# A change to a kernel

A Trainium2 kernel in raw Bass. Each change is traced through the code before it is run; then its result is given, and at the end why.

## The inputs

From the reference program:

~~~python
D_MODEL = 1024
BATCH = 1
SEQ = 256
DEPTH = 1
RET_HEADS = 8
RET_DK = 64
RET_DV = 128
DN_HEADS = 8
DN_DK = 128
DN_DV = 128
CHUNK = 128
SHORT_CONV = 4
FFN_CONV = 3
D_FF = 2816
ROPE_BASE = 10000.0
EPS = 1e-6
GN_EPS = 1e-5
RET_QK = RET_HEADS * RET_DK
RET_V = RET_HEADS * RET_DV
DN_QK = DN_HEADS * DN_DK
DN_V = DN_HEADS * DN_DV
SPLITS = (RET_QK, RET_QK, RET_V, RET_V, DN_QK, DN_QK, DN_V, DN_V, DN_HEADS, DN_HEADS, D_MODEL, D_MODEL)
D_IN = sum(SPLITS)
DN_CONV_CH = 2 * DN_QK + DN_V
DEPTH_2 = 2
N_META = 16
N_MIXERS = 2
EXPAND = 2
D_INNER = EXPAND * D_MODEL
RMS_EPS = 1e-6
N_RWKV_LAYERS = (DEPTH_2 + 1) // 2
N_MLA_LAYERS = DEPTH_2 // 2
RWKV_HEAD = 64
RWKV_HEADS = D_INNER // RWKV_HEAD
DECAY_LORA = 64
AAA_LORA = 64
RWKV_WIDTHS = (D_INNER, D_INNER, D_INNER, D_INNER, DECAY_LORA, AAA_LORA)
N_LERP = len(RWKV_WIDTHS)
RWKV_IN = sum(RWKV_WIDTHS)
GN_EPS_2 = 64e-5
MLA_HEADS = 16
QK_NOPE = 128
QK_ROPE = 64
V_HEAD = 128
Q_LORA = 512
KV_LORA = 256
Q_BLOCK = 128
def setup_inputs(seed=0):
    out = dict(first_inputs(seed))
    for name, value in second_inputs(seed + 1).items():
        if name != "x":
            out[name + "_2"] = value
    return out
def setup_inputs(seed=0):
    import zlib
    import numpy as np
    out = dict(_drawn_inputs(seed))
    spreads = {}
    factors = {'ffn_conv_b': 3.617,
     'rwkv_k_k_2': 3.21,
     'rwkv_ln_w_2': 2.977,
     'mla_q_norm_2': 5.043,
     'mla_kv_norm_2': 3.786,
     'rwkv_ln_b_2': 3.705}
    for name, (base, spread) in spreads.items():
        noise = np.random.default_rng([zlib.crc32(name.encode()), seed]).standard_normal(out[name].shape)
        drawn = base * np.exp(spread * noise) if base else spread * noise
        out[name] = __import__('jax').numpy.asarray(drawn.astype(out[name].dtype))
    for name, factor in factors.items():
        out[name] = (out[name] * factor).astype(out[name].dtype)
    return out
~~~

## The kernel

This version passes the check below. Parts that the changes do not touch are left out, as marked.

~~~python
from contextlib import ExitStack
import numpy as np
# ... lines 3 to 8 stand in the diff
P = 128
D = 1024
DT = D // P
T1 = 256
META = 16
T2 = T1 + META
H1 = 8
CH = 128
DFF = 2816
FT = DFF // P
RH = 32
RN = 64
PAIRS = RH // 2
RCH = [(0, META), (META, CH), (META + CH, CH)]
INNER = 2048
IT = INNER // P
AH = 16
LEVELS = 7
EPS = 1e-6
GN_EPS = 1e-5
GN_EPS_2 = 64e-5
# ... lines 30 to 36 stand in the diff
O_RQ, O_RK, O_RV, O_RG, O_DQ, O_DK, O_DV, O_DZ, O_DB, O_DA, O_GR, O_GD = OFF[:12]
RW_G, RW_WLO = 3 * INNER, 4 * INNER
MLA_CKV, MLA_ROPE, MLA_G = 512, 768, 832
def weight_order():
    def tile(w, k, m, off=0):
        return (w, k * P, [(off + m * P, P)])
    def outs(w, off, ms, kt):
        return [tile(w, k, m, off) for m in ms for k in range(kt)]
    def wide(w, k, off):
# ... lines 46 to 57 left out
    for m in range(FT):
        order += outs("w_up", 0, [m], DT) + outs("w_up", DFF, [m], DT)
    order += outs("w_down", 0, range(8), FT)
# ... lines 61 to 85 left out
assert sum(FILL.values()) == sum(RW_OUTS), sum(FILL.values())
def fill_end(p, slot):
    names = list(FILL)
    n = RW_AHEAD + sum(RW_OUTS) * p + sum(FILL[x] for x in names[:names.index(slot) + 1])
    return min(n, sum(RW_OUTS) * PAIRS)
def outs_at(n):
    q, r = divmod(n, sum(RW_OUTS))
    return 8 * q + sum(1 for i in range(8) if sum(RW_OUTS[:i + 1]) <= r)
# ... lines 94 to 98 left out
assert sum(DN_FILL.values()) == DN_BLOCKS, sum(DN_FILL.values())
def dn_fill_end(g, slot):
    names = list(DN_FILL)
    return DN_BLOCKS * g + sum(DN_FILL[x] for x in names[:names.index(slot) + 1])
NBLOCKS = len(weight_order())
NCHUNKS = -(-NBLOCKS // CB)
# ... lines 105 to 114 left out
def constants():
    f = np.float32
    i, j = np.arange(P)[None, :], np.arange(P)[:, None]
    out = {"ident": np.eye(P), "ones": np.ones((P, P))}
    out["eps"] = np.broadcast_to(np.array([EPS, GN_EPS, GN_EPS_2]), (P, 3))
    out["mean128"] = np.full((P, P), 1 / 128)
    out["center128"] = np.eye(P) - 1 / 128
# ... lines 122 to 124 left out
    out["center64"] = np.eye(P) - half / 64
# ... lines 126 to 128 left out
    lv = np.zeros((LEVELS, P, P))
# ... lines 130 to 133 left out
    sel = np.zeros((P, H1, P))
# ... lines 135 to 137 left out
    for name, n in (("mask_rw", P), ("mask_rw0", META)):
        m = np.zeros((P, 4, n))
# ... lines 140 to 144 left out
    out["reset"] = np.broadcast_to(~np.isin(np.arange(T2), starts) * 1.0, (P, T2))
    inv = (f(10000.0) ** (-np.arange(0, 64, 2, dtype=f) / f(64))).astype(f)
    lane = np.arange(P) % 64
    ang = (np.arange(T2, dtype=f)[None, :] * inv[lane % 32][:, None]).astype(f).astype(np.float64)
    sign = np.where(lane < 32, -1.0, 1.0)[:, None]
    out["cos"], out["sin"] = np.cos(ang), np.sin(ang) * sign
    neg = -3.0e38
    m = np.zeros((P, 384))
    m[:, 0:128] = np.where(j >= i, 0, neg)
    m[:, 256:384] = m[:, 0:128]
    out["amask"] = m
    m = np.zeros((P, T2))
    m[:META, 256:] = np.where(j >= i, 0, neg)[:META, :META]
    out["amask2"] = m
    return out
def decay_table():
    g = 1.0 - 2.0 ** (-5.0 - np.arange(H1, dtype=np.float32))
    lg = np.log(g.astype(np.float64))
    d = np.arange(T1)[None, :] - np.arange(P)[:, None]
    t = np.where(d >= 0, np.exp(lg[:, None, None] * np.maximum(d, 0)), 0) * 0.125
    return t.transpose(1, 0, 2).reshape(P, -1).astype(np.float32)
CONST = constants()
COFF, _at = {}, 0
for _name, _v in CONST.items():
    COFF[_name] = _at
    _at += _v.shape[1]
NCONST = _at
def build(nc, xT, metaT, wstream, vecs, consts, decays, wdbda, wlora, outT):
    ctx = ExitStack()
    with ctx:
        def sb(name, shape):
            return ctx.enter_context(nc.sbuf_tensor(name, shape, F32))
        sems = {}
        def S(name):
            if name not in sems:
                sems[name] = ctx.enter_context(nc.semaphore(name))
            return sems[name]
        loaded = [S(f"weights_loaded{i}") for i in range(SLOTS)]
        ring = sb("ring", [P, SLOTS * CB * P])
        h = sb("h", [P, DT, T2])
        u = sb("u", [P, DT, T2])
        vec = sb("vec", [P, NVEC])
        con = sb("con", [P, NCONST])
# ... lines 188 to 194 stand in the diff
            assert at + n <= ARENA, (at, n)
            v = arena[:, at:at + n]
            if len(dims) == 2:
                v = v.rearrange("p (a b) -> p a b", a=dims[0])
            elif len(dims) == 3:
                v = v.rearrange("p (a b c) -> p a b c", a=dims[0], b=dims[1])
            elif len(dims) == 4:
                v = v.rearrange("p (a b c d) -> p a b c d", a=dims[0], b=dims[1], c=dims[2])
            taken[0] = at + n
# ... lines 204 to 219 left out
        base = 6216 + 6144 + 2048
        Em = area(base, 4, P)
# ... lines 222 to 225 left out
        Ud = area(base + 5 * 512, 4, P)
        Yd = [area(taken[0], 4, P), area(26200, 4, P)]
        rn2b = area(26712, 512)
        vb = area(base + 7 * 512, 4, P)
# ... lines 230 to 232 left out
        kdec = area(taken[0], 2, P)
        eg = area(taken[0], 2, P)
        qd = area(taken[0], 2, P)
        w1T = area(6216 + 6144 + 2048 * 4, 2, P)
        vn0 = area(taken[0], 2, P)
        S1 = area(taken[0], 2, P)
        vn1 = Em[:, 0:2, :]
        up = area(0, 4, T1 + 2)
# ... lines 241 to 246 stand in the diff
        yo = area(8704, PAIRS, T2)
        cs, dd, Wc, kk2, sdk, kp = [area(13056 + i * T2, T2) for i in range(6)]
        Wi, Wp, tk, kkn = cs, dd, kk2, sdk
        bonv = area(14688, 3, T2)
        lo = area(taken[0], T2)
        gin = area(taken[0], 2, 5, T2)
        gate = area(taken[0], 3, T2)
        wl = area(taken[0], INNER)
# ... lines 255 to 263 left out
        def four(flat, at):
            return flat[:, at:at + 4 * P].rearrange("p (a b) -> p a b", a=4)
# ... lines 266 to 292 left out
        bank = [ctx.enter_context(nc.psum_tensor(f"bank{i}", [P, 512], F32)) for i in range(8)]
        def C(name, n=P, rows_=P):
            return con[0:rows_, COFF[name]:COFF[name] + n]
        def V(name, t, rows_=P):
            return vec[0:rows_, VOFF[name] + t:VOFF[name] + t + 1]
        def eps_col(i):
            return con[:, COFF["eps"] + i:COFF["eps"] + i + 1]
        levels = con[:, COFF["levels"]:COFF["levels"] + LEVELS * P].rearrange("p (l n) -> p l n", l=LEVELS)
        sel = con[:, COFF["sel"]:COFF["sel"] + H1 * P].rearrange("p (l n) -> p l n", l=H1)
        def parts(ap, l, odd):
            return ap.rearrange("p m (b e s) -> p m b e s", e=2, s=1 << l)[:, :, :, odd, :]
        def packed(ap, l):
            return ap.rearrange("p (m b s) -> p m b s", m=4, s=1 << l)
        def over(ap, n):
            r, c = ap.shape
            return ap.unsqueeze(1).to_broadcast([r, n, c])
        block = ctx.enter_context(nc.Block())
        outputs = gemm_sizes()
# ... lines 311 to 317 stand in the diff
            first = COFF["mean128"]
# ... lines 319 to 325 stand in the diff
                if c == 1:
                    sp.dma_start(con[:, first:], consts[:, first:]).then_inc(S("con_loaded"), 16)
                    sp.dma_start(decay, decays.rearrange("p (a b) -> p a b", a=8)).then_inc(S("decay_loaded"), 16)
                    sp.dma_start(wdb, wdbda.rearrange("p (a b) -> p a b", a=8)).then_inc(S("wdb_loaded"), 16)
            for half in range(2):
                sp.wait_ge(S("h_tile"), 32 + 4 * (half + 1))
                sp.dma_start(outT[:, 4 * half:4 * half + 4, :], h[:, 4 * half:4 * half + 4, META:]).then_inc(S("out_stored"), 16)
            sp.wait_ge(S("out_stored"), 32)
        @block.tensor
        def _(pe):
            blk = [0]
            pn = [0]
            seen = [-1]
            def weights(width=1):
                b = blk[0]
                c = b // CB
                if c > seen[0]:
                    seen[0] = c
                    pe.wait_ge(loaded[c % SLOTS], 16 * (c // SLOTS + 1))
                at = (b % (CB * SLOTS)) * P
                blk[0] += width
                return ring[:, at:at + width * P]
            def free_bank():
                if pn[0] >= 2:
                    pe.wait_ge(S("proj_taken"), pn[0] - 1)
                b = bank[pn[0] % 2]
                pn[0] += 1
                return b
            def project(rhs, kt, T, signal=None, base=0):
                b = free_bank()
                for k in range(kt):
                    if signal is not None:
                        pe.wait_ge(S(signal), base + k + 1)
                    ins = nc.tensor.matmul(b[:, 0:T], weights(), rhs(k), start=k == 0, stop=k == kt - 1)
                ins.then_inc(S("proj_done"), 1)
            def project_tokens(lhs, kt, spans):
                b0 = blk[0]
                for t, (a, n) in enumerate(spans):
                    blk[0] = b0
                    b = free_bank()
                    for k in range(kt):
                        ins = nc.tensor.matmul(b[0:n, :], lhs(k)[:, a:a + n], weights(4), start=k == 0, stop=k == kt - 1)
                    ins.then_inc(S("proj_done"), 1)
            squares = [0]
            def sum_tile(t, nt, T, slot=0):
                squares[0] += 1
                pe.wait_ge(S("norm_sq"), squares[0])
                ins = nc.tensor.matmul(bank[2][:, 0:T], C("ones"), sq[:, slot + t, 0:T], start=t == 0, stop=t == nt - 1)
                if t == nt - 1:
                    ins.then_inc(S("norm_sum"), 1)
            def norm(nt, T, slot=0):
                for t in range(nt):
                    sum_tile(t, nt, T, slot)
            def project_and_sum(rhs, kt, T):
                for m in range(DT + 2):
                    if m < DT:
                        project(rhs, kt, T)
                    if m >= 2:
                        sum_tile(m - 2, DT, T)
            pe.wait_ge(S("con_first"), 16)
            norm(DT, T1)
            uT = lambda k: u[:, k, 0:T1]
            for m in range(8):
                project(uT, DT, T1, None if m else "u_tile")
            for _g in range(2):
                project_tokens(uT, DT, [(0, P), (P, P)])
            for _m in range(24):
                project(uT, DT, T1)
            pe.wait_ge(S("wdb_loaded"), 16)
            for j in range(2):
                for k in range(DT):
                    ins = nc.tensor.matmul(bank[2][0:8, j * T1:(j + 1) * T1], wdb[:, k, 8 * j:8 * j + 8], uT(k),
                                           start=k == 0, stop=k == DT - 1)
            ins.then_inc(S("dbda_done"), 1)
            for _m in range(8):
                project(uT, DT, T1)
# ... lines 402 to 408 left out
            def ret_scores(hd):
                r = slice(64 * (hd % 2), 64 * (hd % 2) + 64)
# ... lines 411 to 435 left out
            for n in range(8):
                pe.wait_ge(S("l2_sq"), n + 1)
                nc.tensor.matmul(bank[3][:, :], C("ones"), sq2, start=True, stop=True).then_inc(S("l2_sum"), 1)
                project(uT, DT, T1)
# ... lines 440 to 446 left out
            def dn_fill(upto):
                while dn_filled[0] < upto:
                    j, k = divmod(dn_filled[0], DT)
                    if k == 0:
                        if j == 16:
                            pe.wait_ge(S("ret_gated"), 1)
                        dn_current[0] = free_bank()
                    x = u[:, k, 0:T1] if j < 16 else ro[:, k, :]
                    ins = nc.tensor.matmul(dn_current[0][:, 0:T1], weights(), x, start=k == 0, stop=k == DT - 1)
                    if k == DT - 1:
                        ins.then_inc(S("proj_done"), 1)
                    dn_filled[0] += 1
            pe.wait_ge(S("l2_done"), 8)
            for g in range(4):
# ... lines 461 to 470 left out
                for i, hd in enumerate(hs):
                    for c in range(2):
                        m, t = 2 * i + c, slice(c * CH, (c + 1) * CH)
# ... lines 474 to 522 left out
                    ins = nc.tensor.matmul(bank[5][:, i * T1 + P:(i + 1) * T1], vn1[:, i, :], attn[:, 2 * i + 1, :],
                                           start=False, stop=True)
                ins.then_inc(S("dn_o"), 1)
                dn_fill(dn_fill_end(g, "o"))
                pe.wait_ge(S("dn_o_sq"), g + 1)
                nc.tensor.matmul(bank[6][:, :], C("mean128"), sq2, start=True, stop=True).then_inc(S("dn_var"), 1)
                dn_fill(dn_fill_end(g, "var"))
            pe.wait_ge(S("dn_gated"), 1)
            for _m in range(8):
# ... lines 532 to 541 stand in the diff
            wb = []
            for k in range(DT):
                wb.append(weights())
                for j in range(2):
                    ins = nc.tensor.matmul(b[64 * j:64 * j + 64, 0:T2], wb[k][:, 64 * j:64 * j + 64], xs_wa[:, j, k, :],
                                           start=k == 0, stop=k == DT - 1)
            ins.then_inc(S("proj_done"), 1)
            filled = [0]
            current = [None]
            def fill(upto):
                while filled[0] < upto:
                    q, k = divmod(filled[0], sum(RW_OUTS))
                    j = 0
                    while k >= RW_OUTS[j]:
                        k -= RW_OUTS[j]
                        j += 1
                    if k == 0:
# ... lines 559 to 566 left out
                        current[0] = free_bank()
                    b = current[0]
                    if j in (R_W, R_A):
                        r = slice(64 * (j - R_W), 64 * (j - R_W) + 64)
                        ins = nc.tensor.matmul(b[:, 0:T2], wl[r, q * P:(q + 1) * P], lo[r, :], start=True, stop=True)
                    elif j in (R_KK, R_BONUS):
# ... lines 573 to 576 left out
                    if k == RW_OUTS[j] - 1:
                        ins.then_inc(S("proj_done"), 1)
                    filled[0] += 1
            def grams(p, c):
                t0, n = RCH[c]
                t = slice(t0, t0 + n)
                banks = ((5, 6), (2, 3), (4, 7))[c]
                for i in range(2):
                    for j in range(2):
                        r = slice(64 * j, 64 * j + 64)
# ... lines 587 to 598 left out
            def chain_z(p, c):
                t0, n = RCH[c]
                t = slice(t0, t0 + n)
# ... lines 602 to 604 left out
                for j in range(2):
                    f = slice(64 * j, 64 * j + 64)
# ... lines 607 to 611 left out
            def chain_sa(p, c):
                n = RCH[c][1]
                pe.wait_ge(S("rw_z_taken"), 3 * p + c + 1)
                for j in range(2):
                    f = slice(64 * j, 64 * j + 64)
# ... lines 617 to 619 left out
            def chain_y(p, c):
                t0, n = RCH[c]
                t = slice(t0, t0 + n)
# ... lines 623 to 627 left out
                for j in range(2):
                    f = slice(64 * j, 64 * j + 64)
# ... lines 630 to 711 left out
            project_and_sum(lambda k: yo[:, k, :], IT, T2)
            norm(DT, T2)
            u2 = lambda k: u[:, k, :]
            for m in range(2 + 1):
                project(u2, DT, T2, None if m else "u_tile", 2 * DT)
            norm(2, T2)
            for _m in range(4):
                project(u2, DT, T2)
# ... lines 720 to 726 left out
            def project_q(hd):
                if hd % 2 == 0:
                    project(lambda k: cqn[:, k, :], 4, T2)
                    raw = pn[0]
                project(lambda k: cqn[:, k, :], 4, T2)
# ... lines 732 to 735 left out
            def project_k(hd):
                project(lambda k: ckvn[:, k, :], 2, T2)
                in_ready[hd] = pn[0]
            def scores(hd):
                q, k = hin[:, hd % 2, 0, :], hin[:, hd % 2, 1, :]
                r = slice(64 * (hd % 2), 64 * (hd % 2) + 64)
# ... lines 742 to 761 left out
            def values(hd):
# ... lines 763 to 766 left out
                v = slice(hd * P, (hd + 1) * P)
# ... lines 768 to 774 left out
            project(u2, DT, T2)
            pe.wait_ge(S("kr_ready"), 1)
            for hd in range(AH):
# ... lines 778 to 784 left out
                if hd + 1 < AH:
                    project_k(hd + 1)
                    project(u2, DT, T2)
# ... lines 788 to 790 left out
            project_and_sum(lambda k: om[:, k, :], IT, T2)
            assert blk[0] == NBLOCKS
        @block.scalar
        def _(act):
# ... lines 795 to 800 left out
            def take(out, func=ACT.Copy, rows_=slice(0, P), n=T1, **kw):
                i = taken_n[0]
                taken_n[0] += 1
                act.wait_ge(S("proj_done"), i + 1)
# ... lines 805 to 807 left out
                nc.scalar.activation(sq[:, slot, 0:T], src, ACT.Square).then_inc(S("norm_sq"), 1)
            def norm_root(T, width):
                norm_n[0] += 1
                act.wait_ge(S("norm_sum"), norm_n[0])
                nc.scalar.activation(sd[:, 0:T], bank[2][:, 0:T], ACT.Sqrt, bias=eps_col(0), scale=1.0 / width)\
                    .then_inc(S("norm_sd"), 1)
            def norm_of_h(base, T):
                for t in range(DT):
                    if base is not None:
# ... lines 817 to 825 stand in the diff
                        norm_square(h[:, b - 1, META:], b - 1, T1)
                norm_root(T1, D)
            def take_and_square(out, slot):
                i = taken_n[0]
                taken_n[0] += 1
                act.wait_ge(S("proj_done"), i + 1)
                norm_square(bank[i % 2][:, 0:T2], slot, T2)
                nc.scalar.activation(out, bank[i % 2][:, 0:T2], ACT.Copy).then_inc(S("proj_taken"), 1)
            act.dma_start(h[:, :, 0:META], metaT).then_inc(S("x_loaded"), 16)
            act.wait_ge(S("x_loaded"), 32)
            act.wait_ge(S("con_first"), 16)
# ... lines 837 to 861 left out
            for hd in range(H1):
                act.wait_ge(S("ret_out"), hd + 1)
                nc.scalar.activation(ro[:, hd, :], bank[5 + hd % 2][:, 0:T1], ACT.Copy).then_inc(S("ret_out_taken"), 1)
# ... lines 865 to 887 left out
            nc.scalar.activation(cols, bank[3][:, 0:48], ACT.Copy).then_inc(S("cols_taken"), 1)
            dn_took = [0]
            def dn_take(upto):
                while (dn_took[0] + 1) * DT <= upto:
# ... lines 892 to 894 left out
            for g in range(4):
# ... lines 896 to 904 left out
                for i in range(2):
                    hd = 2 * g + i
                    for c in range(2):
                        m = 2 * i + c
                        nc.scalar.activation(vb[:, m, :], bank[6][:, m * P:(m + 1) * P], ACT.Copy, scale=cols[:, 8 * c + hd:8 * c + hd + 1])
                    nc.scalar.activation(kdec[:, i, :], bank[7][:, 2 * i * P:(2 * i + 1) * P], ACT.Copy, scale=cols[:, 32 + hd:33 + hd])
                    ins = nc.scalar.activation(kbg[:, i, :], bank[7][:, (2 * i + 1) * P:(2 * i + 2) * P], ACT.Copy,
# ... lines 912 to 914 left out
                for l in range(1, LEVELS):
                    act.wait_ge(S("dn_t"), 6 * g + l)
                    nc.scalar.activation(packed(Td.rearrange("p a b -> p (a b)"), l), parts(bank[3][:, :].rearrange("p (a b) -> p a b", a=4), l, 0),
                                         ACT.Copy).then_inc(S("dn_t_taken"), 1)
                    act.wait_ge(S("dn_y"), 6 * g + l)
                    act.wait_ge(S("dn_y_zero"), 6 * g + l)
                    nc.scalar.activation(parts(Yd[l % 2], l, 0), packed(bank[2][:, 0:256], l), ACT.Copy).then_inc(S("dn_y_taken"), 1)
                    dn_take(dn_fill_end(g, f"delta{l}"))
                act.wait_ge(S("dn_wv"), g + 1)
                nc.scalar.activation(w1T, bank[2][:, 0:256], ACT.Copy)
                nc.scalar.activation(vn0, bank[2][:, 256:512], ACT.Copy).then_inc(S("dn_wv_taken"), 1)
                dn_take(dn_fill_end(g, "wv"))
                act.wait_ge(S("dn_s"), g + 1)
                nc.scalar.activation(S1, bank[3][:, 0:256], ACT.Copy).then_inc(S("dn_s_taken"), 1)
                dn_take(dn_fill_end(g, "s"))
                act.wait_ge(S("dn_v1"), g + 1)
                nc.scalar.activation(vn1, bank[4][:, 0:256], ACT.Copy).then_inc(S("dn_v1_taken"), 1)
                dn_take(dn_fill_end(g, "v1"))
                act.wait_ge(S("dn_o"), g + 1)
                nc.scalar.activation(sq2, bank[5][:, :], ACT.Square).then_inc(S("dn_o_sq"), 1)
                act.wait_ge(S("dn_var"), g + 1)
                nc.scalar.activation(rn2, bank[6][:, :], ACT.Sqrt, bias=eps_col(0)).then_inc(S("dn_sd"), 1)
                dn_take(dn_fill_end(g, "var"))
            nc.scalar.activation(gr, gr, ACT.Sigmoid)
# ... lines 939 to 945 stand in the diff
                nc.scalar.activation(prod[:, m, :], upc[:, 2 * (m % 2), :], ACT.Silu).then_inc(S("up_silu"), 1)
            for m in range(FT):
# ... lines 948 to 954 stand in the diff
            up_silu(FT - 1)
            take_for_sum(down, DT)
            act.dma_start(wl, wlora).then_inc(S("wl_loaded"), 16)
            norm_of_h(2 * DT, T2)
            act.wait_ge(S("proj_done"), taken_n[0] + 1)
            i = taken_n[0]
            taken_n[0] += 1
            nc.scalar.activation(lo[0:64, :], bank[i % 2][0:64, 0:T2], ACT.Tanh)
            nc.scalar.activation(lo[64:128, :], bank[i % 2][64:128, 0:T2], ACT.Copy).then_inc(S("proj_taken"), 1)
            took = [0]
            def take_rwkv(q, j):
# ... lines 966 to 972 left out
                elif j in (R_W, R_A):
                    i = j - R_W
                    take(gin[:, q % 2, i, :], ACT.Tanh, n=T2, bias=half_bias[:, i * PAIRS + q:i * PAIRS + q + 1], scale=0.5)
                elif j == R_KK:
# ... lines 977 to 979 left out
                elif j in (R_R, R_V):
                    take(gin[:, q % 2, 3 if j == R_R else 4, :], n=T2)
                elif j == R_BONUS:
# ... lines 983 to 985 left out
                else:
                    i = taken_n[0]
                    taken_n[0] += 1
                    act.wait_ge(S("proj_done"), i + 1)
                    nc.scalar.activation(gate[:, q % 3, :], bank[i % 2][:, 0:T2], ACT.Copy)
# ... lines 991 to 993 left out
            def take_until(n):
                while took[0] < outs_at(n):
                    take_rwkv(*divmod(took[0], 8))
# ... lines 997 to 1003 left out
            def chain_z(p, c):
                n = RCH[c][1]
                act.wait_ge(S("rw_z"), 3 * p + c + 1)
                nc.scalar.activation(Zs[0:n, :], bank[5][0:n, 0:P], ACT.Copy).then_inc(S("rw_z_taken"), 1)
            def chain_sa(p, c):
# ... lines 1009 to 1012 left out
                nc.scalar.activation(nSA[0:n, :], bank[6][0:n, 0:P], ACT.Copy).then_inc(S("rw_sa_taken"), 1)
            def take_ys(p):
# ... lines 1015 to 1017 left out
                nc.scalar.activation(ys, bank[7][:, 0:T2], ACT.Copy).then_inc(S("rw_ys"), 1)
# ... lines 1019 to 1032 left out
            for p in range(PAIRS):
# ... lines 1034 to 1039 left out
                for i, c in enumerate((1, 2, 0)):
# ... lines 1041 to 1045 left out
                    nc.scalar.activation(tok[0:n, p % 2, c, 0:2, :], b[0:n, 0:256], ACT.Copy)
                    nc.scalar.activation(tok[0:n, p % 2, c, 2, :], b[0:n, 256:384], ACT.Copy, scale=-1.0)\
                        .then_inc(S("rw_toks_taken"), 1)
                for l in range(1, LEVELS):
                    act.wait_ge(S("rw_t"), 6 * p + l)
                    if l < 4:
                        nc.scalar.activation(T0[0:META].rearrange("p a b -> p (a b)"), bank[2][0:META, 320:352], ACT.Copy)
                    nc.scalar.activation(packed(Tr.rearrange("p a b -> p (a b)"), l), parts(bank[3][:, :].rearrange("p (a b) -> p a b", a=4), l, 0),
                                         ACT.Copy).then_inc(S("rw_t_taken"), 1)
# ... lines 1055 to 1057 left out
                    if l < 4:
                        nc.scalar.activation(Y0[0:META].rearrange("p a b -> p (a b)"), bank[2][0:META, 256:288], ACT.Copy)
                    nc.scalar.activation(parts(Yr[l % 2], l, 0), packed(bank[2][:, 0:256], l), ACT.Copy).then_inc(S("rw_y_taken"), 1)
# ... lines 1061 to 1089 left out
            for g in range(4):
                for t, n in ((0, P), (1, P), (2, META)):
                    take(vt[0:n, t, g * 512:(g + 1) * 512], rows_=slice(0, n), n=512)
# ... lines 1093 to 1099 left out
            def take_k_gate(hd):
# ... lines 1101 to 1105 left out
                act.wait_ge(S("proj_done"), i + 1)
                nc.scalar.activation(hin[:, hd % 2, 2, :], bank[i % 2][:, 0:T2], ACT.Copy)
# ... lines 1108 to 1110 left out
            def take_pT(hd):
                pb = hd % 2
                act.wait_ge(S("at_pT"), hd + 1)
                nc.scalar.activation(pT[:, pb, 0:416], bank[6][:, 0:416], ACT.Copy)
                nc.scalar.activation(pT[0:META, pb, 416:432], bank[6][0:META, 416:432], ACT.Copy).then_inc(S("at_pT_taken"), 1)
# ... lines 1116 to 1135 left out
        def _(dve):
# ... lines 1137 to 1141 left out
                dve.wait_ge(S("dve_chain"), chain[0])
            norm_n = [0]
            def norm(outs, srcs, gains, T, signal, **kw):
                norm_n[0] += 1
                dve.wait_ge(S("norm_sd"), norm_n[0])
                link(V_.reciprocal(rs[:, 0:T], sd[:, 0:T]))
                for o, s, g in zip(outs, srcs, gains):
                    ins = V_.scalar_tensor_tensor(out=o, in0=s, scalar=g, in1=rs[:, 0:T], op0=ALU.mult, op1=ALU.mult)
                    if signal is not None:
                        ins.then_inc(S(signal), 1)
                if signal is None:
                    link(ins)
            V_.memset(raw[:, :, 0:3], 0.0).then_inc(S("raw_zeroed"), 1)
            dve.wait_ge(S("vec_loaded"), 16)
            norm([u[:, t, 0:T1] for t in range(DT)], [h[:, t, META:] for t in range(DT)],
                 [V("g_mix", t) for t in range(DT)], T1, "u_tile")
            dve.wait_ge(S("con_loaded"), 16)
            for s, first in enumerate((8, 0, 16)):
                dve.wait_ge(S("proj_taken"), 12 + 8 * (s + 1))
                for tap in (3, 0, 1, 2):
                    for b in range(8):
                        w = V("dn_conv_w", tap * 24 + first + b)
                        src, dst = raw[:, 8 * s + b, tap:tap + T1], conv[:, 8 * s + b, :]
                        if tap == 3:
# ... lines 1166 to 1180 left out
            for c in range(2):
                t = slice(c * CH, (c + 1) * CH)
                ins = V_.tensor_tensor_scan(rows[0:8, 2, t], rows[0:8, 5, t], rows[0:8, 1, t], 0.0, ALU.mult, ALU.add)
            link(ins)
            V_.tensor_scalar(rows[0:8, 3, 0:CH], rows[0:8, 2, 0:CH], rows[0:8, 2, CH - 1:CH], -1.0, ALU.subtract, ALU.mult)\
# ... lines 1186 to 1227 left out
            for g in range(4):
                dve.wait_ge(S("dn_bcast"), g + 1)
                for i in range(2):
                    hd = 2 * g + i
                    for c in range(2):
                        ins = V_.tensor_scalar(Em[:, 2 * i + c, :], bank[2][:, i * T1 + c * P:i * T1 + (c + 1) * P],
                                               cols[:, 16 + 8 * c + hd:17 + 8 * c + hd], 0.0, ALU.subtract, ALU.min)
# ... lines 1235 to 1244 left out
                V_.tensor_tensor(Ud, idd, AMd[:, 0], ALU.subtract).then_inc(S("dn_step"), 1)
                dve.wait_ge(S("dn_step"), 7 * g + 1)
                for l in range(1, LEVELS):
                    dve.wait_ge(S("dn_delta"), 6 * g + l)
                    V_.tensor_tensor(parts(Ud, l, 1), parts(Ud, l, 1), packed(bank[4][:, 0:256], l), ALU.subtract).then_inc(S("dn_step"), 1)
# ... lines 1250 to 1254 left out
                    ins = V_.scalar_tensor_tensor(out=conv[:, 16 + hd, :], in0=bank[5][:, i * T1:(i + 1) * T1], scalar=V("dn_norm_g", 0),
                                                  in1=rn2[:, i * T1:(i + 1) * T1], op0=ALU.mult, op1=ALU.mult)
                ins.then_inc(S("dn_out"), 1)
            dve.wait_ge(S("dn_out"), 4)
            dve.wait_ge(S("dz_ready"), 1)
            V_.tensor_tensor(conv[:, 16:24, :], conv[:, 16:24, :], dz, ALU.mult).then_inc(S("dn_gated"), 1)
            dve.wait_ge(S("gates_ready"), 1)
            V_.tensor_tensor(gr, gr, u[:, :, 0:T1], ALU.mult)
# ... lines 1263 to 1280 stand in the diff
                        dve.wait_ge(S("ffn_prod"), m - 1)
                    for tap in (2, 0, 1):
                        for j in range(2):
                            w = V("ffn_conv_w", tap * 44 + j * FT + m)
                            src, dst = up[:, s + j, tap:tap + T1], upc[:, s + j, :]
                            if tap == 2:
                                ins = V_.tensor_scalar(dst, src, w, V("ffn_conv_b", j * FT + m), ALU.mult, ALU.add)
                            else:
# ... lines 1289 to 1292 left out
                if m >= 1:
# ... lines 1294 to 1296 left out
                    V_.tensor_tensor(prod[:, m - 1, :], prod[:, m - 1, :], upc[:, s + 1, :], ALU.mult).then_inc(S("ffn_prod"), 1)
            n0 = 92 + 2 * FT
# ... lines 1299 to 1305 left out
            V_.tensor_tensor(dx[:, :, 1:], u[:, :, 0:T2 - 1], u[:, :, 1:], ALU.subtract).then_inc(S("dx_ready"), 1)
# ... lines 1307 to 1327 left out
            def chain_state(p, c):
# ... lines 1329 to 1331 left out
                elif p >= 1:
# ... lines 1333 to 1335 left out
            def feats_decay(q):
# ... lines 1337 to 1342 left out
                link(V_.tensor_tensor(long_cs, long_cs, mids.unsqueeze(2).to_broadcast([P, 2, CH]), ALU.subtract))
                V_.tensor_tensor(fcol[:, q % 3], cs[:, META - 1:META + CH:CH], mids, ALU.add)
                V_.tensor_tensor(dd, cs, sg, ALU.subtract).then_inc(S("rw_cs"), 1)
            def feats_key(q):
                a, k = gin[:, q % 2, 1, :], gin[:, q % 2, 2, :]
                link(V_.tensor_scalar(kp, a, 1.0, V("rwkv_k_a_2", q), ALU.subtract, ALU.mult))
# ... lines 1349 to 1372 left out
            for part in (feats_decay, feats_key, feats_decayed_key, feats_norm, feats_last):
                part(0)
            for p in range(PAIRS):
# ... lines 1376 to 1394 left out
                V_.tensor_tensor(U0[p % 2][0:META], over(C("ident", META, META), 2), AM0[0][0:META], ALU.subtract)
                V_.tensor_tensor(U, over(C("ident"), 4), AMr[0], ALU.subtract).then_inc(S("rw_step"), 1)
                dve.wait_ge(S("rw_step"), 7 * p + 1)
                for l in range(1, LEVELS):
                    dve.wait_ge(S("rw_delta"), 6 * p + l)
                    if l < 4:
                        M = U0[p % 2][0:META]
                        V_.tensor_tensor(M, M, bank[4][0:META, 256:256 + 2 * META].rearrange("p (a b) -> p a b", a=2), ALU.subtract)
                    V_.tensor_tensor(parts(U, l, 1), parts(U, l, 1), packed(bank[4][:, 0:256], l), ALU.subtract).then_inc(S("rw_step"), 1)
# ... lines 1404 to 1409 left out
                    elif p + 1 < PAIRS:
# ... lines 1411 to 1433 left out
            norm([u[:, t, :] for t in range(DT)], [h[:, t, :] for t in range(DT)],
                 [V("norm_pre_2", 8 + t) for t in range(DT)], T2, "u_tile")
# ... lines 1436 to 1489 left out
        def _(pool):
            for g in range(4):
                pool.wait_ge(S("dn_A"), g + 1)
                for l in range(LEVELS):
                    if l >= 2:
                        pool.wait_ge(S("dn_y"), 6 * g + l - 2) if l >= 3 else pool.wait_ge(S("dn_step"), 7 * g + 1)
                    elif g >= 1:
                        pool.wait_ge(S("dn_out"), g)
                    nc.gpsimd.tensor_tensor(AMd[:, l % 2], ATd, over(levels[:, l, :], 4), ALU.mult).then_inc(S("dn_mask"), 1)
                    if l >= 1:
# ... lines 1500 to 1505 stand in the diff
                    ins = nc.gpsimd.tensor_scalar(dst[:, t, :], dx[:, t, :], V("rwkv_mu_2", row * 8 + t), None, ALU.mult)
                ins.then_inc(S("scaled_pool"), 1)
                pool.wait_ge(S("scaled_pool"), row - 1)
                nc.gpsimd.tensor_tensor(dst, dst, u[:, :, :], ALU.add).then_inc(S("lerped_pool"), 1)
            pool.wait_ge(S("lerped_pool"), 2)
            for p in range(PAIRS):
                pool.wait_ge(S("rw_grams_taken"), 3 * p + 2)
                if p >= 1:
# ... lines 1514 to 1533 left out
def gemm_sizes():
    n = [DT] * 8 + [0, 4 * DT] * 2 + [DT] * 56 + [DT] * 24 + [DT] * (2 * FT) + [FT] * 8
# ... lines 1536 to 1542 left out
def kernel(**inputs):
    import concourse.bacc as _bacc
    from concourse.bass_utils import run_bass_kernel_spmd as _run
    a = {k: np.asarray(v) for k, v in inputs.items()}
    two = {k: (v[0] if v.ndim == 3 else v) for k, v in a.items()}
    stream = np.zeros((NCHUNKS, P, CB, P), np.float32)
    for b, (w, r0, pieces) in enumerate(weight_order()):
        at = 0
        for c0, n in pieces:
            stream[b // CB, :, b % CB, at:at + n] = two[w][r0:r0 + P, c0:c0 + n]
            at += n
    vecs = np.zeros((P, NVEC), np.float32)
    for name, n in VECTORS:
        if name == "a_log":
            vecs[:H1, VOFF[name]] = a["dn_a_log"].reshape(-1)
        elif name == "dt_bias":
# ... lines 1559 to 1561 left out
    consts = np.concatenate([v.astype(np.float32) for v in CONST.values()], axis=1)
    arrays = {
        "xT": a["x"].reshape(T1, DT, P).transpose(2, 1, 0),
        "metaT": a["meta_tokens_2"].reshape(META, DT, P).transpose(2, 1, 0),
        "wstream": stream.reshape(NCHUNKS, P, CB * P),
# ... lines 1567 to 1570 left out
        "wlora": np.concatenate([a["rwkv_w2_2"][0], a["rwkv_a2_2"][0]], axis=0),
    }
    arrays = {k: np.ascontiguousarray(v) for k, v in arrays.items()}
    nc = _bacc.Bacc("TRN2", target_bir_lowering=False, num_devices=1, dynamic_dma_scratch_size=1024)
    args = [nc.dram_tensor(k, v.shape, F32, kind="ExternalInput").ap() for k, v in arrays.items()]
# ... lines 1576 to 1578 left out
    got = np.asarray(r.results[0]["outT"])
    return np.ascontiguousarray(got.transpose(2, 1, 0).reshape(1, T1, D))
~~~

## The check

Each version is built for the chip and then run in the instruction-level simulator with its race detector on. The run must end, and the outputs must be finite and agree with the reference within bounds. A version can fail by a data race, a semaphore race, a deadlock, NaN or inf, wrong values, a read of memory that it has not written, or a refusal by the build. The simulator fills memory that was never written with NaN and refuses most reads of bytes that still belong to an earlier tile.

## Change 1, to the kernel above

~~~diff
--- before.py
+++ after.py
@@ -3,6 +3,7 @@
 import concourse.bass as bass
 from concourse import mybir
 F32 = mybir.dt.float32
+F32R = mybir.dt.float32r
 ALU = mybir.AluOpType
 ACT = mybir.ActivationFunctionType
 AX_X = mybir.AxisListType.X
@@ -30,7 +31,10 @@
 DECAY_C = float(np.exp(-0.5))
 SCALE_A = float(192 ** -0.5)
 ARENA = 31860
+FFN_END = 2064 + (FT + DT) * T1
 CB = 16
+UB = 8
+HALVES = 3
 SLOTS = 6
 SPLITS = (512, 512, 1024, 1024, 1024, 1024, 1024, 1024, 8, 8, 1024, 1024)
 OFF = [int(v) for v in np.cumsum((0,) + SPLITS)]
@@ -188,7 +192,15 @@
         sq = sb("sq", [P, DT, T2])
         sd = sb("sd", [P, T2])
         rs = sb("rs", [P, T2])
-        arena = sb("arena", [P, ARENA])
+        with ExitStack() as over_arena:
+            arena = over_arena.enter_context(nc.sbuf_tensor("arena", [P, ARENA], F32))
+        with ExitStack() as over_arena:
+            def part(name, shape, dtype=F32R):
+                return over_arena.enter_context(nc.sbuf_tensor(name, shape, dtype))
+            part("arena_start", [P, FFN_END], F32)
+            w_hi, w_lo = part("w_hi", [P, HALVES, UB * P]), part("w_lo", [P, HALVES, UB * P])
+            u_hi, u_lo = part("u_hi", [P, DT, T1]), part("u_lo", [P, DT, T1])
+            prod_hi, prod_lo = part("prod_hi", [P, FT, T1]), part("prod_lo", [P, FT, T1])
         taken = [0]
         def area(at, *dims):
             n = int(np.prod(dims))
@@ -241,6 +253,7 @@
         upc = area(1040, 4, T1)
         prod = area(2064, FT, T1)
         down = area(taken[0], 8, T1)
+        assert taken[0] == FFN_END
         xs = area(0, 4, DT, T2)
         dx = area(8704, DT, T2)
         xs_wa = area(8704 + 2176, 2, DT, T2)
@@ -311,7 +324,24 @@
         starts = np.cumsum([0] + outputs)
         assert starts[-1] == NBLOCKS, (starts[-1], NBLOCKS)
         last_reader = [int(np.searchsorted(starts, min((c + 1) * CB, NBLOCKS), side="left")) for c in range(NCHUNKS)]
-        BLOCK_STARTS = starts
+        ffn_block = int(starts[92])
+        ffn_units = (2 * FT * DT + DT * FT) // UB
+        ffn_chunk, ffn_chunks = ffn_block // CB, ffn_units * UB // CB
+        assert ffn_block % CB == 0 and (ffn_units * UB) % CB == 0
+        def down_units(b):
+            return min(2 * FT + 3 + FT * (b + 1) // UB, ffn_units)
+        def ends_output(i):
+            return int(np.searchsorted(starts, ffn_block + (i + 1) * UB)) if ffn_block + (i + 1) * UB in starts else None
+        def unit_used(i):
+            if ends_output(i) is not None:
+                return S("proj_done"), ends_output(i)
+            return S("unit_used"), sum(1 for n in range(i + 1) if ends_output(n) is None)
+        def split_lo(engine, ops, i, signal):
+            engine.wait_ge(S("w_hi_ready"), i + 1)
+            at = (ffn_block + i * UB) % (CB * SLOTS) * P
+            engine.wait_ge(loaded[(ffn_chunk + i // 2) % SLOTS], 16 * ((ffn_chunk + i // 2) // SLOTS + 1))
+            ops.tensor_tensor(w_lo[:, i % HALVES, :], ring[:, at:at + UB * P], w_hi[:, i % HALVES, :].bitcast(F32), ALU.subtract)\
+                .then_inc(S(signal), 1)
         @block.sync
         def _(sp):
             sp.dma_start(h[:, :, META:], xT).then_inc(S("x_loaded"), 16)
@@ -319,7 +349,11 @@
             sp.dma_start(con[:, 0:first], consts[:, 0:first]).then_inc(S("con_first"), 16)
             sp.dma_start(vec[:, :], vecs).then_inc(S("vec_loaded"), 16)
             for c in range(NCHUNKS):
-                if c >= SLOTS:
+                before = c - SLOTS - ffn_chunk
+                if 0 <= before < ffn_chunks:
+                    sp.wait_ge(S("w_lo_even"), before + 1)
+                    sp.wait_ge(S("w_lo_odd"), before + 1)
+                elif c >= SLOTS:
                     sp.wait_ge(S("proj_done"), last_reader[c - SLOTS])
                 sp.dma_start(ring[:, (c % SLOTS) * CB * P:(c % SLOTS + 1) * CB * P], wstream[c])\
                   .then_inc(loaded[c % SLOTS], 16)
@@ -532,10 +566,30 @@
                 project(lambda k: conv[:, 16 + k, :], DT, T1)
             pe.wait_ge(S("merged"), 1)
             project_and_sum(lambda k: gr[:, k, :], DT, T1)
+            def project_split(x_hi, x_lo, kt, signal=None):
+                b = free_bank()
+                for k in range(kt):
+                    i, j = divmod(blk[0] - ffn_block, UB)
+                    if j == 0:
+                        pe.wait_ge(S(("w_lo_even", "w_lo_odd")[i % 2]), i // 2 + 1)
+                    blk[0] += 1
+                    if signal is not None:
+                        pe.wait_ge(S(signal), k + 1)
+                    w = slice(j * P, (j + 1) * P)
+                    nc.tensor.matmul(b[:, 0:T1], w_hi[:, i % HALVES, w], x_hi[:, k, :], start=k == 0, stop=False)
+                    nc.tensor.matmul(b[:, 0:T1], w_hi[:, i % HALVES, w], x_lo[:, k, :], start=False, stop=False)
+                    ins = nc.tensor.matmul(b[:, 0:T1], w_lo[:, i % HALVES, w], x_hi[:, k, :], start=False, stop=k == kt - 1)
+                    if j == UB - 1 and k != kt - 1:
+                        ins.then_inc(S("unit_used"), 1)
+                ins.then_inc(S("proj_done"), 1)
             for m in range(2 * FT):
-                project(uT, DT, T1, None if m else "u_tile", DT)
-            pe.wait_ge(S("ffn_prod"), FT)
-            project_and_sum(lambda k: prod[:, k, :], FT, T1)
+                project_split(u_hi, u_lo, DT, None if m else "u_lo_ready")
+            pe.wait_ge(S("prod_split"), FT)
+            for m in range(DT + 2):
+                if m < DT:
+                    project_split(prod_hi, prod_lo, FT)
+                if m >= 2:
+                    sum_tile(m - 2, DT, T1)
             norm(DT, T2)
             pe.wait_ge(S("lerped"), 1)
             b = free_bank()
@@ -817,9 +871,22 @@
                         act.wait_ge(S("h_tile"), base + t + 1)
                     norm_square(h[:, t, T2 - T:], t, T)
                 norm_root(T, D)
+            split = [0]
+            def split_hi(upto):
+                while split[0] < min(upto, ffn_units):
+                    i = split[0]
+                    split[0] += 1
+                    c = ffn_chunk + i // 2
+                    act.wait_ge(loaded[c % SLOTS], 16 * (c // SLOTS + 1))
+                    if i >= HALVES:
+                        act.wait_ge(*unit_used(i - HALVES))
+                    at = (ffn_block + i * UB) % (CB * SLOTS) * P
+                    nc.scalar.activation(w_hi[:, i % HALVES, :], ring[:, at:at + UB * P], ACT.Copy).then_inc(S("w_hi_ready"), 1)
             def take_for_sum(outs, base):
                 for b in range(DT + 1):
                     if b < DT:
+                        if base:
+                            split_hi(down_units(b))
                         take(outs[:, b, :])
                     if b >= 1:
                         act.wait_ge(S("h_tile"), base + b)
@@ -939,7 +1006,11 @@
             nc.scalar.activation(gd, gd, ACT.Sigmoid).then_inc(S("gates_ready"), 1)
             for b in range(8):
                 take(sq[:, b, 0:T1])
+            split_hi(HALVES)
             take_for_sum(conv, 0)
+            for t in range(DT):
+                act.wait_ge(S("u_tile"), DT + t + 1)
+                nc.scalar.activation(u_hi[:, t, :], u[:, t, 0:T1], ACT.Copy).then_inc(S("u_hi_ready"), 1)
             act.wait_ge(S("up_zeroed"), 1)
             def up_silu(m):
                 act.wait_ge(S("upc_ready"), m + 1)
@@ -948,7 +1019,9 @@
                 s = 2 * (m % 2)
                 if m >= 2:
                     act.wait_ge(S("upc_ready"), m - 1)
+                split_hi(2 * m + 3)
                 take(up[:, s, 2:])
+                split_hi(2 * m + 4)
                 take(up[:, s + 1, 2:])
                 if m >= 1:
                     up_silu(m - 1)
@@ -1263,18 +1336,31 @@
             dve.wait_ge(S("proj_taken"), 68 + 16)
             link(V_.tensor_tensor(gd, gd, sq[:, :, 0:T1], ALU.mult))
             V_.tensor_tensor(gr, gr, gd, ALU.add).then_inc(S("merged"), 1)
+            evens = [0]
+            def split_even(upto):
+                while 2 * evens[0] < min(upto, ffn_units):
+                    split_lo(dve, V_, 2 * evens[0], "w_lo_even")
+                    evens[0] += 1
             def add_to_h(outs, first, base):
                 for b in range(DT):
+                    if base:
+                        split_even(down_units(b))
                     dve.wait_ge(S("proj_taken"), first + b + 1)
                     V_.tensor_tensor(h[:, b, META:], h[:, b, META:], outs[:, b, :], ALU.add).then_inc(S("h_tile"), 1)
                 dve.wait_ge(S("h_tile"), base + DT)
+            split_even(HALVES)
             add_to_h(conv, 68 + 16, 0)
             norm([u[:, t, 0:T1] for t in range(DT)], [h[:, t, META:] for t in range(DT)],
                  [V("g_ffn", t) for t in range(DT)], T1, "u_tile")
+            for t in range(DT):
+                dve.wait_ge(S("u_tile"), DT + t + 1)
+                dve.wait_ge(S("u_hi_ready"), t + 1)
+                V_.tensor_tensor(u_lo[:, t, :], u[:, t, 0:T1], u_hi[:, t, :].bitcast(F32), ALU.subtract).then_inc(S("u_lo_ready"), 1)
             V_.memset(up[:, :, 0:2], 0.0).then_inc(S("up_zeroed"), 1)
             for m in range(FT + 1):
                 if m < FT:
                     s = 2 * (m % 2)
+                    split_even(2 * m + 3)
                     dve.wait_ge(S("proj_taken"), 92 + 2 * m + 2)
                     if m >= 2:
                         dve.wait_ge(S("up_silu"), m - 1)
@@ -1500,6 +1586,17 @@
                         if l >= 3:
                             pool.wait_ge(S("dn_delta"), 6 * g + l - 2)
                         nc.gpsimd.memset(parts(Yd[l % 2], l, 1), 0.0).then_inc(S("dn_y_zero"), 1)
+            for m in range(-1, FT + 1):
+                if m < FT:
+                    split_lo(pool, nc.gpsimd, 2 * m + 3, "w_lo_odd")
+                if m >= 1:
+                    pool.wait_ge(S("ffn_prod"), m)
+                    nc.gpsimd.tensor_copy(prod_hi[:, m - 1, :], prod[:, m - 1, :]).then_inc(S("prod_hi_ready"), 1)
+                    pool.wait_ge(S("prod_hi_ready"), m)
+                    nc.gpsimd.tensor_tensor(prod_lo[:, m - 1, :], prod[:, m - 1, :], prod_hi[:, m - 1, :].bitcast(F32), ALU.subtract)\
+                        .then_inc(S("prod_split"), 1)
+            for i in range(2 * FT + 3, ffn_units, 2):
+                split_lo(pool, nc.gpsimd, i, "w_lo_odd")
             pool.wait_ge(S("dx_ready"), 1)
             for row, dst in ((2, xs[:, 2]), (3, xs[:, 3])):
                 for t in range(DT):
~~~

### Trace

1. Hunks in order:
   - `F32R`, `FFN_END = 2064 + 30*256 = 9744`, `UB = 8` and `HALVES = 3` are added.
   - `arena` is allocated and released, then `arena_start`, `w_hi/w_lo`, `u_hi/u_lo` and `prod_hi/prod_lo` are laid over it.
   - Unit helpers and `split_lo` are added; `BLOCK_STARTS` is dropped.
   - SP waits on `w_lo_even/odd` for chunks that reuse FFN slots.
   - PE gets `project_split`, with three matmuls per block.
   - ACT gets `split_hi` and the `u_hi` copies.
   - DVE gets `split_even` and `u_lo`.
   - Pool splits odd units and `prod`.

2. Sizes in float columns:
   - `w_hi` 9744..12816, `w_lo` ..15888, `u_hi` ..17936.
   - `u_lo` ..19984, `prod_hi` ..25616, `prod_lo` ..31248.
   - The end is below `ARENA` 31860, so the overlay needs no extra space if it starts where the arena started. The release of the first stack makes that the natural placement. Whether another tensor is allocated after the arena lies in left-out lines.

3. Block counts: `starts[92] = 64 + 64 + 448 + 192 = 768`, and 768/16 = chunk 48. Units: (352+176)/8 = 66, so 33 chunks. Both asserts hold. Ring offset: unit i sits in chunk 48 + i//2, and 768 mod 96 = 0, so unit 0 is at slot 0, matching 48 % 6 = 0.

4. Do PE increments match `unit_used`? Units 0..43 each end an output, so `ends_output(i) = 93 + i`. In the down part outputs end every 22 blocks; multiples of 8 occur at 88 and 176, that is units 54 and 65. PE does `if j == UB - 1 and k != kt - 1: ins.then_inc(S("unit_used"), 1)`, which skips exactly those. The counts agree.

5. Reuse of `w_hi[i % 3]`: ACT does `act.wait_ge(*unit_used(i - HALVES))`, so the three matmuls of unit i-3 have completed. `w_lo[i % 3]` is written after `w_hi_ready >= i+1`, which comes after that wait. PE waits even or odd at `i // 2 + 1`: unit 0 needs even 1, unit 1 odd 1, unit 65 odd 33. A finished `w_lo` implies a finished `w_hi`. Three halves are never overwritten while in use.

6. Ring reuse: chunk 54 waits `w_lo_even >= 1` and `w_lo_odd >= 1`, which are units 0 and 1, exactly chunk 48. Both ACT and the subtracting engine have then read it, and PE no longer reads the ring there. Chunk 86 waits 33 and 33. Chunk 87 returns to `last_reader[81]`. The last FFN load is chunk 80, so `weights()` afterwards sees a new c and waits `loaded` itself. One load per slot is outstanding, so the increments of 16 are not ambiguous.

7. Can the first split stall? ACT runs `split_hi(HALVES)` after 84 takes, needing chunks 48 and 49. Those wait for the readers of chunks 42 and 43, ending at blocks 688 and 704. `starts[84] = 704`, so both are already satisfied. DVE's `split_even(HALVES)` does units 0 and 2; Pool's m=-1 does unit 1.

8. Up loop: at m=0, ACT's `split_hi(3)` is empty. It takes output 92, then unit 3 waits `proj_done >= 93`, already met by that take. At m=10, `split_hi(23)` makes unit 22, needing unit 19 (output 111). PE needs `w_lo` of 19 for that, which Pool made at m=8 after `ffn_prod >= 7` at the latest. DVE at m=10 needs `w_hi_ready >= 23` before its wait on `proj_taken`; ACT makes it before its take, depending only on older DVE work. At m=21, ACT reaches unit 45, DVE unit 44, Pool unit 45. No cycle appears.

9. Down loop: `down_units(0) = 49`. Unit 46 needs unit 43, 47 needs 44, 48 needs 45. PE starts after `prod_split >= 22`, which Pool gives at m=22 before its tail units. Output 0 uses 44..46: 44 and 45 exist, and DVE makes 46 at the head of `add_to_h`. For b generally, the highest unit made, minus three, is 43 + floor(22(b+1)/8), completed within output b. `down_units(7)` clips to 66, so all 33 evens are made; Pool's range 47..65 finishes the odds. `sum_tile(m-2)` depends on ACT trip m-1, whose splits need only output m-1. The DVE call passing the down base is in a left-out line; ACT's twin prints `take_for_sum(down, DT)`.

10. Does early writing of 9744..15888 hit live data? `conv` ends at 12360 by 6216+6144, so `w_hi` covers conv tiles 13..23. PE reads `conv[:, 16 + k, :]` for outputs 76..83; ACT has waited for their `proj_done` through `take(sq...)`. Dn temporaries at 14408 upward were read before `dn_gated`, which precedes those outputs. The conv result taken next is tiles 0..7, 6216..8264, clear of the new parts.

11. `gr` and `gd` stay live here: DVE reads both and PE reads `gr` until output 91. Their addresses are among the left-out areas. A place inside 12360..14408 would be a race, but nothing printed puts them there. This stays open.

12. Later writes over the overlay: `u_hi` waits `u_tile >= 9..16`, after the norm that follows all `gr` matmuls. `prod_hi` starts after `ffn_prod`. Does the `wl` DMA (19312..21360) hit `u_lo` or `prod_hi`? ACT issues it after `take_for_sum(down, DT)`, so all down outputs are done. `dx` and `lo` also follow the FFN.

13. First-read checks: `u_lo` on DVE waits `u_tile` and `u_hi_ready`; PE waits `u_lo_ready >= k+1`. `prod_lo` on Pool waits `prod_hi_ready`, which covers the Trainium skill's GPSIMD warning that consecutive Pool instructions do not synchronise the cores. No Pool operand is in PSUM.

14. Operand rules: both matmul operands are F32R tensors written as F32R; subtractions read through `bitcast(F32)`. N = 256 fits one bank. One start per output; the remaining matmuls accumulate. The dropped product is lo×lo, small beside the rest. The Trainium skill does not say whether Pool may write float32r.

15. Weighing: semaphore arithmetic, ring reuse and half reuse all close. The riskiest access is ACT's first `w_hi` write over the old `conv`, closed for conv by `take(sq[:, b, 0:T1])` and its `proj_done` waits. The unseen place of `gr`/`gd` (race) and the overlay's allocation remain as residual risks. The forecast is a pass.

Verdict before the run: it passes the check (chance of passing: 73 in 100).

### Result

The version passed the check.

## Why change 1 passed

A near version failed with a data race:

~~~text
RaceCondition: Single-core race (core 0)
WRITE(w_hi) without proper synchronization with prior op WRITE(arena) that updates decay_loaded to 16, but this WRITE only waited on decay_loaded >= 0. The prior op is SDMA packets on HWDGE queue of SP (qSPDynamicHW) engines 0,1,2,3,4,5,6,7,8,9,10,11,12,13,14,15 (#6 on engine 0).
Prior Instruction I-58 :  SP DMACopy out=[dt.float32@arena_set+22344:[[31860, 128], [1, 2048]]] in=[dt.float32@decays_set:[[2048, 128], [1, 2048]]] queue=qSPDynamicHW mode=Copy oob_is_err=True cce_op=AluOpType.bypass single_packet=False ant_dge_precooked=True  update:S[decay_loaded]+=16
[cut]
~~~

From that version to this one (the hunks that bear on the fault; 8 others are left out):

~~~diff
--- before.py
+++ after.py
@@ -189,9 +193,13 @@
         sd = sb("sd", [P, T2])
         rs = sb("rs", [P, T2])
-        with nc.sbuf_tensor("arena", [P, ARENA], F32) as arena:
-            pass
-        with nc.sbuf_tensor("pad", [P, 22600], F32) as pad:
-            with nc.sbuf_tensor("w_hi", [P, 4096], mybir.dt.float32r) as w_hi:
-                pass
+        with ExitStack() as over_arena:
+            arena = over_arena.enter_context(nc.sbuf_tensor("arena", [P, ARENA], F32))
+        with ExitStack() as over_arena:
+            def part(name, shape, dtype=F32R):
+                return over_arena.enter_context(nc.sbuf_tensor(name, shape, dtype))
+            part("arena_start", [P, FFN_END], F32)
+            w_hi, w_lo = part("w_hi", [P, HALVES, UB * P]), part("w_lo", [P, HALVES, UB * P])
+            u_hi, u_lo = part("u_hi", [P, DT, T1]), part("u_lo", [P, DT, T1])
+            prod_hi, prod_lo = part("prod_hi", [P, FT, T1]), part("prod_lo", [P, FT, T1])
         taken = [0]
         def area(at, *dims):
@@ -822,7 +872,20 @@
                     norm_square(h[:, t, T2 - T:], t, T)
                 norm_root(T, D)
+            split = [0]
+            def split_hi(upto):
+                while split[0] < min(upto, ffn_units):
+                    i = split[0]
+                    split[0] += 1
+                    c = ffn_chunk + i // 2
+                    act.wait_ge(loaded[c % SLOTS], 16 * (c // SLOTS + 1))
+                    if i >= HALVES:
+                        act.wait_ge(*unit_used(i - HALVES))
+                    at = (ffn_block + i * UB) % (CB * SLOTS) * P
+                    nc.scalar.activation(w_hi[:, i % HALVES, :], ring[:, at:at + UB * P], ACT.Copy).then_inc(S("w_hi_ready"), 1)
             def take_for_sum(outs, base):
                 for b in range(DT + 1):
                     if b < DT:
+                        if base:
+                            split_hi(down_units(b))
                         take(outs[:, b, :])
                     if b >= 1:
@@ -944,5 +1007,9 @@
             for b in range(8):
                 take(sq[:, b, 0:T1])
+            split_hi(HALVES)
             take_for_sum(conv, 0)
+            for t in range(DT):
+                act.wait_ge(S("u_tile"), DT + t + 1)
+                nc.scalar.activation(u_hi[:, t, :], u[:, t, 0:T1], ACT.Copy).then_inc(S("u_hi_ready"), 1)
             act.wait_ge(S("up_zeroed"), 1)
             def up_silu(m):
@@ -1156,7 +1225,5 @@
                 if signal is None:
                     link(ins)
-            dve.wait_ge(S("con_first"), 16)
             V_.memset(raw[:, :, 0:3], 0.0).then_inc(S("raw_zeroed"), 1)
-            V_.tensor_copy(w_hi[:, 0:10], con[:, 0:10]).then_inc(S("whi"), 1)
             dve.wait_ge(S("vec_loaded"), 16)
             norm([u[:, t, 0:T1] for t in range(DT)], [h[:, t, META:] for t in range(DT)],
@@ -1507,4 +1587,15 @@
                             pool.wait_ge(S("dn_delta"), 6 * g + l - 2)
                         nc.gpsimd.memset(parts(Yd[l % 2], l, 1), 0.0).then_inc(S("dn_y_zero"), 1)
+            for m in range(-1, FT + 1):
+                if m < FT:
+                    split_lo(pool, nc.gpsimd, 2 * m + 3, "w_lo_odd")
+                if m >= 1:
+                    pool.wait_ge(S("ffn_prod"), m)
+                    nc.gpsimd.tensor_copy(prod_hi[:, m - 1, :], prod[:, m - 1, :]).then_inc(S("prod_hi_ready"), 1)
+                    pool.wait_ge(S("prod_hi_ready"), m)
+                    nc.gpsimd.tensor_tensor(prod_lo[:, m - 1, :], prod[:, m - 1, :], prod_hi[:, m - 1, :].bitcast(F32), ALU.subtract)\
+                        .then_inc(S("prod_split"), 1)
+            for i in range(2 * FT + 3, ffn_units, 2):
+                split_lo(pool, nc.gpsimd, i, "w_lo_odd")
             pool.wait_ge(S("dx_ready"), 1)
             for row, dst in ((2, xs[:, 2]), (3, xs[:, 3])):
~~~

The easiest place to break is the overlay. `arena` is released, and the new parts take its columns again under other names: `w_hi` 9744..12816, `w_lo` to 15888, `u_hi` to 17936, `u_lo` to 19984, `prod_hi` to 25616, `prod_lo` to 31248. Every first write must therefore follow all work on the old arena there.

The near version shows the danger. Its `pad` put `w_hi` at column 22600, and DVE ran `V_.tensor_copy(w_hi[:, 0:10], con[:, 0:10])` after only `dve.wait_ge(S("con_first"), 16)`. The message names that write against the DMA into `arena_set+22344`, 2048 columns, signalled by `decay_loaded`. The rule, from the message: an engine's write must be ordered after the earlier DMA's completion; the semaphore of a load issued before that DMA, as `con_first` is here, is no substitute.

Here no new part is written that early. Columns 22344..24392 now lie in `prod_hi`, which Pool writes after `pool.wait_ge(S("ffn_prod"), m)`, far behind the retention work; the wait on `decay_loaded` itself is in left-out lines. `w_hi` is first written by `split_hi(HALVES)`, after `take(sq[:, b, 0:T1])` has waited for outputs 76..83, the last readers of the `conv` tiles beneath it. Its later reuse is held by `act.wait_ge(*unit_used(i - HALVES))`.

On a chip. No chip run of this version is shown, and a pass in the simulator leaves that open.

The trace in hindsight. The forecast was right. Step 10 decided it for `w_hi`, together with step 12's `u_tile` and `ffn_prod` orders and step 5's reuse waits. One count in step 5 is wrong: unit i-3 has eight blocks of three matmuls, so 24 matmuls and not three; its conclusion stands, since the increment waited for is on the unit's last matmul. 

The near message settles step 2's doubt about placement: a tensor entered after the release lands on the arena's columns. The pass settles step 11 for the simulator: wherever `gr` and `gd` lie, no race was reported. It also settles step 14: Pool's float32r writes were accepted.

Never tested was the decay load at 22344..24392, which lies under `prod_hi`. Steps 2 and 11 rested on left-out lines, as did step 9 for DVE's call with the down base.

To carry over. When tensors are laid over a released arena, list for each new part the old columns beneath it, pending DMA loads included, and find the wait that puts its first write after each load's completion and all other work on those columns, reads and writes.
